# A change to a kernel

A Trainium2 kernel in raw Bass. Each change is traced through the code before it is run; then its result is given, and at the end why.

## The inputs

From the reference program:

~~~python
D_MODEL = 1024
BATCH = 1
SEQ = 512
DEPTH = 2
GRID_W = 64
HEAD_DIM = 64
BRANCH_WIDTH = 512
N_BRANCHES = 4
FOURIER_GROUPS = 8
FOURIER_GROUP_DIM = BRANCH_WIDTH // FOURIER_GROUPS
GQA_Q_HEADS = 8
GQA_KV_HEADS = 2
MLSTM_HEADS = 4
MLSTM_HEAD_DIM = BRANCH_WIDTH // MLSTM_HEADS
MLSTM_CHUNK = 128
DIFF_HEADS = 4
DIFF_QK_DIM = 64
DIFF_V_DIM = 2 * DIFF_QK_DIM
REL_BUCKETS = 32
REL_MAX_DIST = 128
Q_BLOCK = 128
D_FF = 2816
CONV_W = 3
ROPE_BASE = 10000.0
EPS = 1e-6
A_W = BRANCH_WIDTH
B_Q_W = GQA_Q_HEADS * HEAD_DIM
B_KV_W = GQA_KV_HEADS * HEAD_DIM
C_W = BRANCH_WIDTH
C_GATE_W = 4 * MLSTM_HEADS
D_QK_W = DIFF_HEADS * 2 * DIFF_QK_DIM
D_V_W = DIFF_HEADS * DIFF_V_DIM
GATE_W = N_BRANCHES * D_MODEL
SPLIT_WIDTHS = (A_W, B_Q_W, B_KV_W, B_KV_W, C_W, C_W, C_W, C_W, C_GATE_W, D_QK_W, D_QK_W, D_V_W, GATE_W)
IN_WIDTH = A_W + B_Q_W + 2 * B_KV_W + 4 * C_W + C_GATE_W + 2 * D_QK_W + D_V_W + GATE_W
F32 = jnp.float32
SC_WIDTH = 512
SC_TAPS = 3
DA_HEADS = 8
def setup_inputs(seed=0):
    out = dict(first_inputs(seed))
    for name, value in second_inputs(seed + 1).items():
        if name != "x":
            out[name + "_2"] = value
    return out
def setup_inputs(seed=0):
    import zlib
    import numpy as np
    out = dict(_drawn_inputs(seed))
    spreads = {}
    factors = {'qk_norm_g': 8.0,
     'mlstm_norm_g': 3.571,
     'b_cc_2': 3.967,
     'ln_cc_b_2': 7.27,
     'b_ffn_conv_2': 3.568}
    for name, (base, spread) in spreads.items():
        noise = np.random.default_rng([zlib.crc32(name.encode()), seed]).standard_normal(out[name].shape)
        drawn = base * np.exp(spread * noise) if base else spread * noise
        out[name] = __import__('jax').numpy.asarray(drawn.astype(out[name].dtype))
    for name, factor in factors.items():
        out[name] = (out[name] * factor).astype(out[name].dtype)
    return out
~~~

## The kernel

This version passes the check below. Parts that the changes do not touch are left out, as marked.

~~~python
from contextlib import ExitStack
import numpy as np
import concourse.bass as bass
from concourse import mybir
F32 = mybir.dt.float32
F32R = mybir.dt.float32r
ALU = mybir.AluOpType
ACT = mybir.ActivationFunctionType
AX_X = mybir.AxisListType.X
P = 128
S = 512
NT = S // P
D_MODEL = 1024
KT = D_MODEL // P
DEPTH = 2
EPS = 1e-6
HEAD_DIM = 64
WIDTH = 512
BT = WIDTH // P
D_FF = 2816
FT = D_FF // P
N_BRANCHES = 4
MLSTM_HEADS = 4
DIFF_HEADS = 4
DIL_HEADS = 8
# ... lines 26 to 28 left out
FAR = 3e38
# ... lines 30 to 35 left out
def column_plan():
# ... lines 37 to 46 left out
    plan, at = {}, 0
    for name, n in names:
        plan[name] = (at, n)
        at += n
    return plan, at
COLS, N_COLS = column_plan()
def lam_init(layer):
    return 0.8 - 0.6 * float(np.exp(-0.3 * layer))
class Counts:
# ... lines 56 to 58 left out
        self.table = self.dft = self.gates = self.ln = self.u = self.x = 0
    def copy(self):
        c = Counts()
        c.g, c.G, c.square, c.added, c.summed = self.g, self.G, self.square, self.added, self.summed
        c.stat, c.norm, c.vt, c.unit, c.head, c.group = self.stat, self.norm, self.vt, self.unit, self.head, self.group
        c.y, c.mix, c.merged, c.ffn, c.rope = self.y, self.mix, self.merged, self.ffn, self.rope
        c.fourier, c.table, c.dft, c.gates, c.ln = self.fourier, self.table, self.dft, self.gates, self.ln
        c.u, c.x = self.u, self.x
        return c
# ... lines 68 to 84 stand in the diff
GATE_B, GATE_C, XA = range(0, 4), range(4, 8), range(36, 40)
def plan_stages():
    stages = []
    n = Counts()
    def add(kind, **what):
# ... lines 90 to 100 stand in the diff
        n.added += 0 if on_pe else KT
        n.u += KT if split else 0
        add("stat", on_pe=on_pe)
# ... lines 104 to 134 stand in the diff
        weights("up", src, 2 * FT, KT, 2 * FT, w=w, b=b, causal=causal)
        n.ffn += FT
    add("refresh", gain="norm_mix0")
# ... lines 138 to 165 stand in the diff
        mix(l, 2)
        add("fourier")
        n.fourier += 4
# ... lines 169 to 174 left out
        weights("down", f"w_down{l}", 2 * KT, FT // 2, KT, gain=None if last else f"norm_mix{l + 1}",
                split=not last, residual=True)
        refreshed(not last)
    add("post_norm", gain="final_gain", next_gain="second0_0", source="x")
    n.x += KT
# ... lines 180 to 190 stand in the diff
            proj("w_in_odd", 0, range(0, 8))
            add("glu")
            proj("w_in_odd", 8, SECOND_QKV, taps=7 * 12)
# ... lines 194 to 202 left out
        refreshed(True, on_pe=True)
# ... lines 204 to 213 left out
def each(eng, n, body, first=0):
    k = (n - first) // 2
    par = first % 2
# ... lines 217 to 233 left out
def wait(eng, sem, value):
    if not isinstance(value, int) or value > 0:
        eng.wait_ge(sem, value)
def build_program(nc, dram, out):
    stages = plan_stages()
# ... lines 239 to 241 left out
    def sb(name, shape, dt=F32, at=None):
        size = int(np.prod(shape[1:])) * 4
        if at is None:
            at = top[0]
            top[0] = -(-(at + size) // 32) * 32
        assert at + size <= nc.sbuf_usable_end, (name, at + size, nc.sbuf_usable_end)
        return nc.alloc_sbuf_tensor_at(name, list(shape), dt, offset=at)
    TILE = S * 4
    with ctx:
        x = sb("x", [P, KT, S])
        u_at = top[0]
        u_hi = sb("u_hi", [P, KT, S], F32R)
        u_lo_at = top[0]
        u_lo = sb("u_lo", [P, KT, S], F32R)
# ... lines 256 to 260 left out
        arena = top[0]
        top[0] = arena + 2 * FT * TILE
        proj = sb("proj", [P, 2 * FT, S], at=arena)
        merged = sb("merged", [P, KT, S], at=arena)
# ... lines 265 to 270 stand in the diff
        v_at = arena + 16 * TILE
        v_tok = sb("v_tok", [P, NT, S], at=v_at)
        probs_t = sb("probs_t", [P, NT, S], at=v_at + NT * TILE)
# ... lines 274 to 293 left out
        wk = sb("wk", [P, 6, S])
# ... lines 295 to 299 left out
        small = sb("small", [P, 16])
        EPS_C, QG, DG, LAM, LSUM, LEXP, DSUM = 0, 1, 3, 5, 7, 11, 15
# ... lines 302 to 314 left out
        bank = [ctx.enter_context(nc.psum_tensor(f"bank{i}", [P, S], F32)) for i in range(8)]
        GATE, SMALL, TP, PV, SUM = 2, 3, 6, 7, 7
# ... lines 317 to 319 left out
        consts_in = sem("consts_in")
# ... lines 321 to 323 left out
        w_used = sem("w_used")
        acc_read = sem("acc_read")
# ... lines 326 to 344 left out
        n_sq = sem("n_sq")
        n_sum = sem("n_sum")
        n_std = sem("n_std")
        n_done = sem("n_done")
# ... lines 349 to 360 left out
        pv_read = sem("pv_read")
        y_hi_done = sem("y_hi_done")
# ... lines 363 to 384 left out
        lam_sum = sem("lam_sum")
        lam_exp = sem("lam_exp")
# ... lines 387 to 389 left out
        const_list = [(ident, "ident"), (pair_ones, "pair_ones"),
# ... lines 391 to 396 left out
        def col(name, k, tap=0, per=0):
            first = COLS[name][0] + tap * per
# ... lines 399 to 401 left out
        def unit_place(st, idx):
            return idx // NT, idx % NT
        def qkv_tiles(what, j):
# ... lines 405 to 411 stand in the diff
        CAUSAL = ("dilated", "stick")
        gemms = [s for s in stages if s.kind in ("proj", "mix", "out", "up", "down")]
        chunk_blocks = [s.blocks for s in gemms for _ in range(s.chunks)]
        block = ctx.enter_context(nc.Block())
        @block.sync
        def _(sp):
            half = KT // 2
            sp.dma_start(x[:, 0:half, :], dram["xT"][:, 0:half, :]).then_inc(x_in[0], 16)
            sp.dma_start(cols[:], dram["cols"]).then_inc(x_in[0], 16)
            sp.dma_start(ones[:], dram["ones"]).then_inc(x_in[0], 16)
            sp.dma_start(x[:, half:KT, :], dram["xT"][:, half:KT, :]).then_inc(x_in[1], 16)
            for st in gemms:
                n = st.blocks * P
                src = dram[st.src]
                def load(c, par):
                    g, slot = st.at.g + c, (st.at.g + par) % 2
# ... lines 428 to 435 left out
        def _(pool):
            pool.sem_inc(lo_done, 2)
            for st in gemms:
                n = st.blocks * P
                def low(c, par):
                    g, slot = st.at.g + c, (st.at.g + par) % 2
# ... lines 442 to 446 left out
        def _(pe):
            pe.sem_inc(w_used, 2)
            def products(acc, slot, block0, xs, first, last, ready=None):
                for k, (xh, xl) in enumerate(xs):
                    if ready:
                        pe.wait_ge(ready[0], ready[1] + k + 1)
                    at = slice((block0 + k) * P, (block0 + k + 1) * P)
                    wh, wl = w_hi[:, slot, at], w_lo[:, slot, at]
                    pe.matmul(acc, wh, xh, start=first and k == 0, stop=False)
                    pe.matmul(acc, wh, xl, start=False, stop=False)
                    mm = pe.matmul(acc, wl, xh, start=False, stop=last and k == len(xs) - 1)
# ... lines 458 to 464 stand in the diff
                pe.wait_ge(acc_read, st.at.G + c + 1)
                products(acc[:], slot, 0, xs, True, True, ready).then_inc(w_used, 1)
            def one_per_chunk(st, xs, ready):
                chunk(st, 0, 0, xs, ready)
                each(pe, st.chunks, lambda c, par: chunk(st, c, par, xs), first=1)
            def mix_chunk(st, c, par, ready=None):
                g, slot = st.at.g + c, (st.at.g + par) % 2
                pe.wait_ge(lo_done, g + 3)
# ... lines 473 to 479 stand in the diff
                        chunk(f, c, c % 2, us)
                    else:
                        mix_chunk(f, c, c % 2, (y_ready, f.at.y - BT) if c == 0 else None)
            def do_setup(st):
                pe.wait_ge(consts_in, ALL_CONSTS)
# ... lines 485 to 508 left out
            def do_mix(st):
                mix_chunk(st, 0, 0, (y_ready, st.at.y - BT))
                each(pe, st.chunks, lambda c, par: mix_chunk(st, c, par), first=1)
            def do_out(st):
# ... lines 513 to 516 left out
            def do_up(st):
                one_per_chunk(st, us, (u_ready, st.at.u - KT))
            def do_down(st):
                hs = tiles(h_hi, h_lo, FT)
                half = FT // 2
                def body(m, par, first=False):
                    acc = bank[(st.at.G + par) % 2]
                    pe.wait_ge(acc_read, st.at.G + m + 1)
                    for j in range(2):
                        slot = (st.at.g + j) % 2
                        pe.wait_ge(lo_done, st.at.g + 2 * m + j + 3)
                        products(acc[:], slot, 0, hs[half * j:half * (j + 1)], j == 0, j == 1,
                                 (h_ready, st.at.ffn - FT + half * j) if first else None).then_inc(w_used, 1)
                body(0, 0, True)
                each(pe, KT, body, first=1)
            def do_normed(st):
                sums = {"qk": pair_ones, "mlstm": ones, "diff": ones}[st.what]
                for i in range(len(st.tiles)):
                    q = st.at.norm + i
# ... lines 536 to 550 stand in the diff
                        mm = pe.transpose(bank[SMALL + i % 2][:, t * P:(t + 1) * P],
                                          proj[:, v, t * P:(t + 1) * P], ident[:])
                    mm.then_inc(vt_done, 1)
                pe.wait_ge(v_copied, st.at.vt + len(st.tiles))
# ... lines 555 to 560 stand in the diff
                                      decay[0:HEAD_DIM, t * P:(t + 1) * P], ident[0:HEAD_DIM, 0:HEAD_DIM])
                mm.then_inc(g_turned, 1)
                pe.wait_ge(g_copied, st.at.gates + 1)
            def do_units(st):
                what, total = st.what, st.heads * NT
                def cast(idx):
                    j, i = unit_place(st, idx)
                    if i == 0:
                        wait(pe, pre_ready, st.at.unit + idx)
# ... lines 570 to 601 left out
                def mixed(j):
# ... lines 603 to 608 left out
                    for t in range(NT):
                        lo = t * P if what in CAUSAL else 0
# ... lines 611 to 620 left out
                for idx in range(total + 1):
# ... lines 622 to 627 left out
                    else:
                        if idx + 2 < total:
                            scores(idx + 2)
                        filled(st, idx)
                    if idx < total:
# ... lines 633 to 638 stand in the diff
                def features(f):
                    wait(pe, pq_copied, 2 * (st.at.fourier + f))
                    for t in range(NT):
# ... lines 642 to 645 left out
                def tokens(f):
                    pe.wait_ge(pq_copied, 2 * (st.at.fourier + f + 1))
                    wait(pe, y_ready, st.at.y + f)
# ... lines 649 to 659 left out
            def do_layer_norm(st):
                for k in range(2):
                    pe.wait_ge(ln_in if k == 0 else ln_act, 4 if k == 0 else BT)
                    for t in range(BT):
                        mm = pe.matmul(bank[SMALL + k][:], ones[:], proj[:, t, :] if k == 0 else wk[:, t, :],
                                       start=t == 0, stop=t == BT - 1)
                    mm.then_inc(ln_sum, 1)
# ... lines 667 to 680 stand in the diff
                act.wait_ge(raw_in[slot], 8 * (g - slot) + 16)
                act.wait_ge(w_used, g + 1)
                act.activation(w_hi[:, slot, 0:n], w_raw[:, slot, 0:n], ACT.Copy).then_inc(hi_done, 1)
            def ahead(st, c, par, looped):
                g = st.at.g + c + 2
                slot = (st.at.g + par) % 2
# ... lines 687 to 690 left out
            def steps(st, body, per=1):
# ... lines 692 to 700 left out
            def split_u(k, gain):
                act.activation(tile(u_hi, k), tile(x, k), ACT.Copy, scale=col(gain, k)).then_inc(u_hi_done, 1)
            def tanh(st, c, par):
                gate = padded[:, par, 0:S]
                act.wait_ge(gate_ready, st.at.mix + c + 2)
                act.activation(gate, gate, ACT.Tanh, scale=0.5).then_inc(tanh_done, 1)
            def filled(st, idx):
                for f, c in st.fill.get(idx, ()):
                    if f.kind == "mix":
# ... lines 710 to 721 stand in the diff
                if st.kind == "refresh":
                    act.wait_ge(dve_step, 1)
                for k in range(KT):
# ... lines 725 to 730 left out
                    if k >= 2:
# ... lines 732 to 737 stand in the diff
            def do_stat(st):
                if st.on_pe:
# ... lines 740 to 742 left out
                act.activation(wk[:, 5, :], bank[SUM][:], ACT.Sqrt, scale=1.0 / D_MODEL, bias=small[:, EPS_C:EPS_C + 1])\
# ... lines 744 to 751 stand in the diff
                src = bass.AP(tensor=scratch.tensor, offset=P - 1, ap=[[n - 1, P], [P * n, heads], [1, width]])
                act.dma_start(table[:], src).then_inc(table_in, 16)
            def do_proj(st):
                steps(st, lambda c, par, looped: ahead(st, c, par, looped))
            def do_mix(st):
# ... lines 757 to 763 left out
            def residual(st, c, par):
                act.wait_ge(acc_read, st.at.G + c + 3)
                act.wait_ge(ss_added, st.at.added + c + 1)
                src = x if st.residual else out_out if st.kind == "out" else down_out
# ... lines 768 to 770 left out
            def do_out(st):
# ... lines 772 to 775 left out
            def do_down(st):
# ... lines 777 to 781 left out
            def do_up(st):
                gelu = ACT.Silu if st.causal else ACT.Gelu_apprx_tanh
                def body(f, par, looped):
# ... lines 785 to 789 left out
                    act.activation(tile(h_hi, f), wk[:, 4 + par, :], ACT.Copy).then_inc(h_hi_done, 1)
                steps(st, body, 2)
            def do_normed(st):
                dim = HEAD_DIM if st.what == "qk" else P
                act.wait_ge(acc_read, st.at.G + 2)
                wait(act, pv_read, st.at.group)
                wait(act, tp_done, st.at.unit)
# ... lines 797 to 814 stand in the diff
                for i in range(len(st.tiles)):
                    act.wait_ge(vt_done, st.at.vt + i + 1)
                    act.activation(v_tok[:, :, i * P:(i + 1) * P],
                                   bank[SMALL + i % 2][:].rearrange("p (t f) -> p t f", t=NT), ACT.Copy).then_inc(v_copied, 1)
            def do_gates(st):
                act.wait_ge(g_biased, st.at.gates + 1)
# ... lines 821 to 823 left out
                own.settle()
# ... lines 825 to 830 stand in the diff
            def do_units(st):
                what, total = st.what, st.heads * NT
                def weigh(idx):
# ... lines 834 to 847 left out
                    elif what == "mlstm":
                        spans = [slice(0, (i + 1) * P), slice(i * P, S)]
                        for d in range(2):
                            e = wk[:, 2 * b + d, spans[d]]
                            act.activation(e, e, ACT.Exp, bias=sc[:, 2 + d:3 + d])
                            ins = act.activation(sc[:, 4 + d:5 + d], decay_t[:, i, 32 * d + j:32 * d + j + 1], ACT.Exp,
                                                 scale=-1.0, bias=sc[:, 2 + d:3 + d])
# ... lines 855 to 875 left out
                for idx in range(total + 1):
# ... lines 877 to 880 left out
                    filled(st, idx)
            def do_dft(st):
# ... lines 883 to 889 stand in the diff
                        if st.at.ln:
                            act.wait_ge(ln_act, 2 * BT + 1)
                        else:
                            act.wait_ge(ya_ready, t + 1)
# ... lines 894 to 900 stand in the diff
                for f in range(BT + 1):
                    if f < BT:
                        for half in range(2):
                            act.wait_ge(pq_done, 2 * (st.at.fourier + f) + half + 1)
                            if f >= 2:
                                act.wait_ge(four_done, st.at.fourier + f - 1)
                            act.activation(wk[:, 2 * (f % 2) + half, :], bank[SMALL + half][:], ACT.Copy).then_inc(pq_copied, 1)
                    if f >= 1:
                        act.wait_ge(four_done, st.at.fourier + f)
# ... lines 910 to 914 left out
            def do_layer_norm(st):
                for t in range(BT):
                    act.wait_ge(ln_in, 4 + t + 1)
                    act.activation(wk[:, t, :], proj[:, t, :], ACT.Square).then_inc(ln_act, 1)
# ... lines 919 to 921 left out
                for t in range(BT):
                    act.wait_ge(ln_in, 8 + t + 1)
# ... lines 924 to 930 stand in the diff
                if st.kind in handlers and not st.inline:
                    handlers[st.kind](st)
        @block.vector
        def _(dve):
# ... lines 935 to 989 left out
            def proj_chunk(st, c, par, dst):
                dve.wait_ge(w_used, st.at.g + c + 3)
                TT(tile(proj, dst), bank[(st.at.G + par) % 2][:], rstd[:], ALU.mult).then_inc(acc_read, 1)
# ... lines 993 to 1009 left out
            def mix_gate(st, c, par):
                dve.wait_ge(gate_done, st.at.mix + c + 1)
                TT(padded[:, par, 0:S], bank[GATE][:], rstd[:], ALU.mult).then_inc(gate_ready, 1)
            def mix_branch(st, c, par):
                part = padded[:, par, 0:S]
                dve.wait_ge(tanh_done, st.at.mix + c + 1)
                dve.wait_ge(w_used, st.at.g + c + 3)
                into = tile(merged, c) if st.first_branch else part
                STT(into, part, 1.0, bank[(st.at.G + par) % 2][:], ALU.add, ALU.mult).then_inc(acc_read, 1)
                if st.first_branch:
                    return
                dve.wait_ge(acc_read, st.at.G + c + 3)
                if not st.last_branch:
                    TT(tile(merged, c), tile(merged, c), part, ALU.add).then_inc(dve_step, 1)
                    return
                TT(part, tile(merged, c), part, ALU.add).then_inc(mg_ready, 1)
                dve.wait_ge(mg_hi_done, st.at.merged + c + 1)
                STT(tile(mg_lo, c), part, 0.5, tile(mg_hi, c).bitcast(F32), ALU.mult, ALU.subtract).then_inc(mg_split, 1)
            def merged_written(st, chunks):
# ... lines 1029 to 1034 stand in the diff
                    mix_branch(st, c, par)
                each(dve, st.chunks, body)
                merged_written(st, st.chunks)
            def residual(st, c, par):
                acc = bank[(st.at.G + par) % 2]
                if st.residual:
                    TT(tile(x, c), tile(x, c), acc[:], ALU.add).then_inc(acc_read, 1)
                else:
                    dve.tensor_copy(tile(out_out if st.kind == "out" else down_out, c), acc[:]).then_inc(acc_read, 1)
# ... lines 1044 to 1046 left out
            def do_out(st):
# ... lines 1048 to 1052 left out
            def do_down(st):
# ... lines 1054 to 1058 left out
            def do_up(st):
# ... lines 1060 to 1084 left out
            def do_post_norm(st):
                src = {"out": out_out, "down": down_out, "x": x}[st.source]
                for k in range(KT + 2):
# ... lines 1088 to 1093 left out
                    if st.source != "x" and 1 <= k <= KT:
                        own.settle(1 if k < KT else 0)
                        TT(tile(x, k - 1), tile(x, k - 1), tile(src, k - 1), ALU.add).then_inc(x_ready, 1)
                    if not st.final and k >= 2:
                        split_u(k - 2, st.at.u + k - 2, st.next_gain)
            def do_normed(st):
                dve.wait_ge(acc_read, st.at.G + 2)
                l = st.layer
                for i, t in enumerate(st.tiles):
                    q = st.at.norm + i
                    r = wk[:, 4 + i % 2, :]
                    gain = {"qk": small[:, QG + l:QG + l + 1] if i < 4 else col(f"k_gain{l}", 0),
                            "mlstm": col(f"mlstm_gain{l}", i), "diff": small[:, DG + l:DG + l + 1]}[st.what]
                    dve.wait_ge(n_std, q + 1)
                    own.did(dve.reciprocal(r, wk[:, 2 + i % 2, :]))
                    own.settle()
                    if st.what == "mlstm":
                        own.did(STT(proj[:, t, :], proj[:, t, :], gain, r, ALU.mult, ALU.mult))
                        own.settle()
                        dve.wait_ge(o_gate, MLSTM_HEADS * l + i + 1)
# ... lines 1114 to 1119 stand in the diff
                    a, b = wk[:, 2 * (i % 2), :], wk[:, 2 * (i % 2) + 1, :]
                    own.did(TT(a, proj[:, t, :], cos[:], ALU.mult))
                    dve.wait_ge(rot_done, st.at.rope + i + 1)
# ... lines 1123 to 1128 stand in the diff
                TS(gates, gates, col(f"gate_bias{st.layer}", 0), None, ALU.add).then_inc(g_biased, 1)
                own.did(dve.memset(decay[0:HEAD_DIM, :], 0.0))
                dve.wait_ge(g_log, st.at.gates + 1)
                dve.wait_ge(g_biased, st.at.gates + 1)
# ... lines 1133 to 1139 left out
                own.did(dve.tensor_tensor_scan(decay[32:32 + H, ::-1], one[32:32 + H].to_broadcast([H, S]),
                                               log_f[32:32 + H, ::-1], 0.0, ALU.mult, ALU.add))
# ... lines 1142 to 1147 stand in the diff
                    dve.wait_ge(table_in, 16 * st.at.table)
                def pre(idx):
# ... lines 1150 to 1155 left out
                    wait(dve, probs_ready, n - 1)
# ... lines 1157 to 1160 left out
                    elif what == "diff":
                        for m in range(2):
                            ins = dve.tensor_tensor_reduce(
                                out=wk[:, 2 * b + m, :], in0=bank[2 + 2 * b + m][:], in1=diff_table[:, j, x0:x0 + S],
                                scale=-HEAD_DIM ** -0.5, scalar=FAR, op0=ALU.add, op1=ALU.min, accum_out=sc[:, m:m + 1])
# ... lines 1166 to 1183 left out
                def weights(idx):
# ... lines 1185 to 1203 left out
                    elif what == "mlstm":
                        past, future = wk[:, 2 * b, 0:w], wk[:, 2 * b + 1, i * P:S]
                        qk = bank[SMALL]
# ... lines 1207 to 1230 left out
                def copy_out(j):
                    group = st.at.group + j // st.per_group
# ... lines 1233 to 1252 stand in the diff
                    own.settle()
                pre(0)
                for idx in range(total + 2):
                    if idx + 1 < total:
# ... lines 1257 to 1276 stand in the diff
                    TT(y_lo[:, f, :], bank[PV][:], y_hi[:, f, :].bitcast(F32), ALU.subtract).then_inc(y_ready, 1)
            def even_conv(t):
# ... lines 1279 to 1295 left out
            def do_layer_norm(st):
# ... lines 1297 to 1358 left out
def lay_out(a):
# ... lines 1360 to 1363 left out
        at, n = COLS[name]
        cols[:, at:at + n] = np.asarray(v).reshape(n, P).T
    pair = np.concatenate([np.r_[HEAD_DIM * t:HEAD_DIM * (t + 1), HEAD_DIM * (4 + t):HEAD_DIM * (5 + t)] for t in range(4)])
    for l in range(DEPTH):
        w = a["w_in"][l]
        at = dict(zip("a bq bk bv cq ck cv co cg dq dk dv gates".split(),
                      np.cumsum([0, 512, 512, 128, 128, 512, 512, 512, 512, 16, 512, 512, 512])))
        cg = np.zeros((D_MODEL, P), np.float32)
        bias = np.zeros(P, np.float32)
        for part, gate in ((0, 1), (32, 3), (64, 0), (96, 2)):
# ... lines 1374 to 1380 stand in the diff
            gate = w[:, at["gates"] + n * D_MODEL:at["gates"] + (n + 1) * D_MODEL]
            wb = a["w_branch"][l, n]
# ... lines 1383 to 1385 left out
        for name, up, down in ((f"{l}", a["w_up"][l], a["w_down"][l]), (f"2_{l}", a["w_up_2"][l], a["w_down_2"][l])):
# ... lines 1387 to 1423 left out
    dram = {name: nc.dram_tensor(f"in_{name}", a.shape, F32, kind="ExternalInput").ap() for name, a in arrays.items()}
# ... lines 1425 to 1429 left out
~~~

## The check

Each version is built for the chip and then run in the instruction-level simulator with its race detector on. The run must end, and the outputs must be finite and agree with the reference within bounds. A version can fail by a data race, a semaphore race, a deadlock, NaN or inf, wrong values, a read of memory that it has not written, or a refusal by the build. The simulator fills memory that was never written with NaN and refuses most reads of bytes that still belong to an earlier tile.

## Change 1, to the kernel above

~~~diff
--- before.py
+++ after.py
@@ -68,17 +68,19 @@
 class Stage:
     def __init__(self, kind, at, src=None, chunks=0, blocks=0, first=0, dst=(), taps=0, what=None, tiles=(), layer=0,
                  heads=0, per_group=1, second=False, first_branch=False, last_branch=False, gain=None, next_gain=None,
-                 split=False, residual=False, w=None, b=None, causal=False, source=None, final=False, on_pe=False):
+                 split=False, residual=False, w=None, b=None, causal=False, source=None, final=False, on_pe=False,
+                 second_y=False, fresh=True, inline=False):
         self.kind, self.at, self.src, self.chunks, self.blocks, self.first = kind, at, src, chunks, blocks, first
         self.dst, self.taps, self.what, self.tiles, self.layer = list(dst), taps, what, list(tiles), layer
         self.heads, self.per_group, self.second = heads, per_group, second
         self.first_branch, self.last_branch, self.gain, self.next_gain = first_branch, last_branch, gain, next_gain
         self.split, self.residual, self.w, self.b, self.causal = split, residual, w, b, causal
         self.source, self.final, self.on_pe = source, final, on_pe
-        self.inline = False
+        self.second_y, self.fresh = second_y, fresh
+        self.inline = inline
         self.fill = {}
 D_QK, D_V = range(0, 8), range(24, 28)
-C_QKV, C_O, C_GATES = range(28, 40), range(24, 28), 40
+C_QK, C_V, C_O, C_GATES = range(28, 36), range(36, 40), range(24, 28), 40
 B_Q, B_K, B_V = range(36, 40), 42, 43
 A_IN = range(28, 32)
 SECOND_QKV = range(24, 36)
@@ -90,11 +92,23 @@
         st = Stage(kind, n.copy(), **what)
         stages.append(st)
         return st
+    queue = []
     def weights(kind, src, chunks, blocks, groups, first=0, **what):
+        assert not queue
         st = add(kind, src=src, chunks=chunks, blocks=blocks, first=first, **what)
         n.g += chunks
         n.G += groups
         return st
+    def queued(kind, src, chunks, blocks, first, **what):
+        st = add(kind, src=src, chunks=chunks, blocks=blocks, first=first, inline=True, **what)
+        st.at.g += len(queue)
+        st.at.G += len(queue)
+        queue.extend((st, c) for c in range(chunks))
+    def between(st, steps):
+        for step in steps:
+            st.fill.setdefault(step, []).append(queue.pop(0))
+            n.g += 1
+            n.G += 1
     def refreshed(split, on_pe=False):
         n.square += KT
         n.summed += KT if on_pe else 0
@@ -104,31 +118,31 @@
         n.stat += 1
     def proj(src, first, dst, taps=0):
         weights("proj", src, len(dst), KT, len(dst), first=first, dst=dst, taps=taps)
-    def normed(what, tiles, l):
-        add("normed", what=what, tiles=tiles, layer=l)
+    def queued_proj(src, first, dst):
+        queued("proj", src, len(dst), KT, first, dst=dst)
+    def normed(what, tiles, l, fill=()):
+        st = add("normed", what=what, tiles=tiles, layer=l)
         n.norm += len(tiles)
-    def vprep(tiles):
-        add("vprep", tiles=tiles)
+        between(st, fill)
+    def vprep(tiles, fresh=True):
+        add("vprep", tiles=tiles, fresh=fresh)
         n.vt += len(tiles)
-    def units(what, heads, per_group, l=0, fill=(), over=None, taps=0):
+    def units(what, heads, per_group, l=0, fill=0, over=None, taps=0):
         st = add("units", what=what, heads=heads, per_group=per_group, layer=l, taps=taps)
         n.unit += heads * NT
         n.head += heads
         n.group += heads // per_group
-        behind = len(stages)
-        for plan in fill:
-            plan()
-        work = []
-        for f in stages[behind:]:
-            f.inline = True
-            work += [(f, c) for c in range(f.chunks)]
-        for k in range(len(work)):
-            st.fill.setdefault(k * (over or heads * NT) // len(work), []).append(work[k])
-    def post(tiles, second=False):
-        add("post", tiles=tiles, second=second)
+        between(st, [k * (over or heads * NT) // fill for k in range(fill)])
+    def post(tiles, second=False, second_y=False, fill=()):
+        st = add("post", tiles=tiles, second=second, second_y=second_y)
         n.y += len(tiles)
-    def mix(l, b):
-        weights("mix", f"w_mix{l}", KT, KT + BT, KT, first=b * KT, first_branch=b == 0, last_branch=b == N_BRANCHES - 1)
+        between(st, fill)
+    def mix(l, b, plan=weights):
+        what = dict(first=b * KT, first_branch=b == 0, last_branch=b == N_BRANCHES - 1, second_y=b == 1)
+        if plan == weights:
+            weights("mix", f"w_mix{l}", KT, KT + BT, KT, **what)
+        else:
+            queued("mix", f"w_mix{l}", KT, KT + BT, **what)
         n.mix += KT
         n.merged += KT if b == N_BRANCHES - 1 else 0
     def up(src, w, b, causal):
@@ -138,28 +152,36 @@
     refreshed(True, on_pe=True)
     for l in range(DEPTH):
         w_in = f"w_in{l}"
+        before = n.g
         proj(w_in, 0, D_QK[:2])
         if l == 0:
             add("setup")
-        add("table", what="diff")
+        proj(w_in, 2, D_QK[2:])
+        add("table", what="diff", first=before)
         n.table += 1
-        proj(w_in, 2, D_QK[2:])
         proj(w_in, 8, D_V)
         vprep(D_V)
-        units("diff", DIFF_HEADS, 1, l, fill=[lambda: proj(w_in, 12, [*C_QKV, *C_O, C_GATES])])
-        normed("diff", D_QK[:4], l)
+        queued_proj(w_in, 12, [C_GATES, *C_V, *C_O, *C_QK])
+        units("diff", DIFF_HEADS, 1, l, fill=11)
+        vprep(C_V, fresh=False)
+        normed("diff", D_QK[:4], l, fill=range(4))
+        gates = add("gates", layer=l)
+        n.gates += 1
+        between(gates, [0, 0])
         post(D_QK[:4])
-        add("gates", layer=l)
-        n.gates += 1
-        vprep(C_QKV[8:])
-        units("mlstm", MLSTM_HEADS, 1, l, fill=[lambda: mix(l, 0), lambda: proj(w_in, 29, [*B_Q, B_K, B_V])])
-        normed("mlstm", C_QKV[:4], l)
-        post(C_QKV[:4])
-        normed("qk", [*B_Q, B_K], l)
-        add("rope", tiles=[*B_Q, B_K])
+        queued_proj(w_in, 29, [*B_Q, B_K, B_V])
+        mix(l, 0, queued)
+        units("mlstm", MLSTM_HEADS, 1, l, fill=8)
+        normed("mlstm", C_QK[:4], l, fill=[0, 2])
+        post(C_QK[:4], second_y=True, fill=[0])
+        normed("qk", [*B_Q, B_K], l, fill=[0, 2])
+        rope = add("rope", tiles=[*B_Q, B_K])
         n.rope += 5
+        between(rope, [1])
         vprep([B_V])
-        units("gqa", 8, 2, l, fill=[lambda: mix(l, 1), lambda: proj(w_in, 35, A_IN)])
+        mix(l, 1, queued)
+        queued_proj(w_in, 35, A_IN)
+        units("gqa", 8, 2, l, fill=12)
         add("dft")
         n.dft += 1
         post(B_Q)
@@ -180,11 +202,12 @@
     refreshed(True, on_pe=True)
     for l in range(DEPTH):
         if l == 0:
-            add("table", what="dilated")
+            add("table", what="dilated", first=n.g)
             n.table += 1
             proj("w_in_even", 12, SECOND_QKV)
             vprep(SECOND_QKV[8:])
-            units("dilated", DIL_HEADS, 2, fill=[lambda: proj("w_in_even", 0, [*GATE_B, *GATE_C, *XA])], over=24)
+            queued_proj("w_in_even", 0, [*GATE_B, *GATE_C, *XA])
+            units("dilated", DIL_HEADS, 2, fill=12, over=24)
             post([*GATE_B, *SECOND_QKV[:4]], True)
             weights("out", "w_out_even", KT, KT, KT)
         else:
@@ -265,6 +288,8 @@
         y_at = arena + KT * TILE
         y_hi = sb("y_hi", [P, BT, S], F32R, at=y_at)
         y_lo = sb("y_lo", [P, BT, S], F32R, at=y_at + BT * TILE)
+        y2_hi = sb("y2_hi", [P, BT, S], F32R, at=arena + 32 * TILE)
+        y2_lo = sb("y2_lo", [P, BT, S], F32R, at=arena + 24 * TILE)
         diff_table = sb("diff_table", [P, DIFF_HEADS, 2 * S - P], at=y_at)
         dil_table = sb("dil_table", [P, DIL_HEADS, S], at=y_at)
         cc_in = sb("cc_in", [P, BT, PAD], at=y_at)
@@ -405,7 +430,7 @@
             if what == "diff":
                 return D_QK[j], D_QK[DIFF_HEADS + j], None, slice(P * j, P * j + P)
             if what == "mlstm":
-                return C_QKV[j], C_QKV[MLSTM_HEADS + j], slice(0, P), slice(P * j, P * j + P)
+                return C_QK[j], C_QK[MLSTM_HEADS + j], slice(0, P), slice(P * j, P * j + P)
             if what == "gqa":
                 return B_Q[j // 2], B_K, head_rows(j), head_rows(j)
             return SECOND_QKV[j // 2], SECOND_QKV[BT + j // 2], head_rows(j), slice(HEAD_DIM * j, HEAD_DIM * j + HEAD_DIM)
@@ -458,7 +483,7 @@
                 return mm
             def tiles(hi, lo, n):
                 return [(hi[:, k, :], lo[:, k, :]) for k in range(n)]
-            us, ys = tiles(u_hi, u_lo, KT), tiles(y_hi, y_lo, BT)
+            us, ys, ys2 = tiles(u_hi, u_lo, KT), tiles(y_hi, y_lo, BT), tiles(y2_hi, y2_lo, BT)
             def chunk(st, c, par, xs, ready=None):
                 g, slot, acc = st.at.g + c, (st.at.g + par) % 2, bank[(st.at.G + par) % 2]
                 pe.wait_ge(lo_done, g + 3)
@@ -473,7 +498,8 @@
                 pe.wait_ge(gate_ready, st.at.mix + c + 1)
                 products(bank[GATE][:], slot, 0, us, True, True).then_inc(gate_done, 1)
                 pe.wait_ge(acc_read, st.at.G + c + 1)
-                products(bank[(st.at.G + par) % 2][:], slot, KT, ys, True, True, ready).then_inc(w_used, 1)
+                products(bank[(st.at.G + par) % 2][:], slot, KT, ys2 if st.second_y else ys, True, True,
+                         ready).then_inc(w_used, 1)
             def filled(st, idx):
                 for f, c in st.fill.get(idx, ()):
                     if f.kind == "proj":
@@ -536,15 +562,18 @@
                     pe.wait_ge(n_sq, q + 1)
                     wait(pe, n_std, q - 1)
                     pe.matmul(bank[SMALL + i % 2][:], sums[:], wk[:, i % 2, :], start=True, stop=True).then_inc(n_sum, 1)
+                    filled(st, i)
                 pe.wait_ge(n_std, st.at.norm + len(st.tiles))
             def do_rope(st):
                 pe.wait_ge(n_done, st.at.norm)
                 for i, t in enumerate(st.tiles):
                     wait(pe, rope_done, st.at.rope + i - 1)
                     pe.matmul(bank[SMALL + i % 2][:], rot[:], proj[:, t, :], start=True, stop=True).then_inc(rot_done, 1)
+                    filled(st, i)
                 pe.wait_ge(rope_done, st.at.rope + len(st.tiles))
             def do_vprep(st):
-                pe.wait_ge(acc_read, st.at.G + 2)
+                if st.fresh:
+                    pe.wait_ge(acc_read, st.at.G + 2)
                 for i, v in enumerate(st.tiles):
                     wait(pe, v_copied, st.at.vt + i - 1)
                     for t in range(NT):
@@ -555,6 +584,7 @@
             def do_gates(st):
                 pe.wait_ge(g_biased, st.at.gates + 1)
                 pe.matmul(bank[SMALL][0:HEAD_DIM, :], shift[:], proj[:, C_GATES, :], start=True, stop=True).then_inc(g_moved, 1)
+                filled(st, 0)
                 pe.wait_ge(g_scan, st.at.gates + 1)
                 for t in range(NT):
                     mm = pe.transpose(bank[SMALL + 1][:, t * HEAD_DIM:(t + 1) * HEAD_DIM],
@@ -633,6 +663,9 @@
                         turn(idx)
                     if idx >= 1 and idx % NT == 0:
                         mixed(idx // NT - 1)
+            def do_post(st):
+                for k in range(len(st.tiles)):
+                    filled(st, k)
             def do_fourier(st):
                 pe.wait_ge(acc_read, st.at.G + 2)
                 pe.wait_ge(dft_in, 16 * st.at.dft)
@@ -667,14 +700,12 @@
                 pe.wait_ge(ln_act, BT + 1)
             handlers = dict(setup=do_setup, refresh=do_norm, post_norm=do_norm, stat=do_stat, proj=do_proj, mix=do_mix,
                             out=do_out, up=do_up, down=do_down, normed=do_normed, rope=do_rope, vprep=do_vprep,
-                            gates=do_gates, units=do_units, fourier=do_fourier, layer_norm=do_layer_norm)
+                            gates=do_gates, units=do_units, post=do_post, fourier=do_fourier, layer_norm=do_layer_norm)
             for st in stages:
                 if st.kind in handlers and not st.inline:
                     handlers[st.kind](st)
         @block.scalar
         def _(act):
-            for dst, name in const_list:
-                act.dma_start(dst if isinstance(dst, bass.AP) else dst[:], dram[name]).then_inc(consts_in, 16)
             own = Steps(act, act_step)
             def high(g, slot, blocks):
                 n = blocks * P
@@ -710,12 +741,12 @@
                         tanh(f, c, c % 2)
                     ahead(f, c, c % 2, False)
             def do_setup(st):
+                act.wait_ge(lam_sum, 1)
+                act.activation(small[:, LEXP:LEXP + 4], small[:, LSUM:LSUM + 4], ACT.Exp).then_inc(lam_exp, 1)
                 act.wait_ge(bias_vecs, 1)
                 for scratch, vec, heads, n in ((diff_scratch, vec_diff, DIFF_HEADS, 2 * S), (dil_scratch, vec_dil, DIL_HEADS, 640)):
                     rows = vec[:].rearrange("h (a n) -> h a n", a=1).to_broadcast([heads, P, n])
                     act.dma_start(scratch, rows).then_inc(bias_out, 16)
-                act.wait_ge(lam_sum, 1)
-                act.activation(small[:, LEXP:LEXP + 4], small[:, LSUM:LSUM + 4], ACT.Exp).then_inc(lam_exp, 1)
             def do_norm(st):
                 if st.final:
                     return
@@ -732,6 +763,9 @@
                         act.wait_ge(sq_summed, st.at.summed + k - 1)
                     act.activation(wk[:, k % 2, :], tile(x, k), ACT.Square).then_inc(sq_done, 1)
                     split_u(k, st.next_gain or st.gain)
+                    if st.kind == "refresh" and k == 0:
+                        for dst, name in const_list:
+                            act.dma_start(dst if isinstance(dst, bass.AP) else dst[:], dram[name]).then_inc(consts_in, 16)
                     if st.kind == "refresh" and k in (KT // 2, KT // 2 + 2):
                         g = (k - KT // 2) // 2
                         high(g, g, chunk_blocks[g])
@@ -744,8 +778,7 @@
                    .then_inc(std_ready, 1)
             def do_table(st):
                 act.wait_ge(bias_out, 32)
-                if st.at.g:
-                    act.wait_ge(w_used, st.at.g + 2 - (2 if st.what == "diff" else 0))
+                wait(act, w_used, st.first + 2 if st.first else 0)
                 heads, width, scratch, table = ((DIFF_HEADS, 2 * S - P, diff_scratch, diff_table) if st.what == "diff"
                                                 else (DIL_HEADS, S, dil_scratch, dil_table))
                 n = scratch.shape[2]
@@ -797,18 +830,23 @@
                 if st.what == "mlstm":
                     for h in range(MLSTM_HEADS):
                         act.activation(proj[:, C_O[h], :], proj[:, C_O[h], :], ACT.Sigmoid).then_inc(o_gate, 1)
-                for i in range(len(st.tiles) + 1):
+                def square(i):
+                    act.activation(wk[:, i % 2, :], proj[:, st.tiles[i], :], ACT.Square).then_inc(n_sq, 1)
+                square(0)
+                square(1)
+                for i in range(len(st.tiles)):
                     q = st.at.norm + i
-                    if i < len(st.tiles):
-                        if i >= 2:
-                            act.wait_ge(n_sum, q - 1)
-                        act.activation(wk[:, i % 2, :], proj[:, st.tiles[i], :], ACT.Square).then_inc(n_sq, 1)
-                    if i >= 1:
-                        act.wait_ge(n_sum, q)
-                        if i >= 3:
-                            act.wait_ge(n_done, q - 2)
-                        act.activation(wk[:, 2 + (i - 1) % 2, :], bank[SMALL + (i - 1) % 2][:], ACT.Sqrt, scale=1.0 / dim,
-                                       bias=small[:, EPS_C:EPS_C + 1]).then_inc(n_std, 1)
+                    act.wait_ge(n_sum, q + 1)
+                    if i >= 2:
+                        act.wait_ge(n_done, q - 1)
+                    act.activation(wk[:, 2 + i % 2, :], bank[SMALL + i % 2][:], ACT.Sqrt, scale=1.0 / dim,
+                                   bias=small[:, EPS_C:EPS_C + 1]).then_inc(n_std, 1)
+                    if i + 2 < len(st.tiles):
+                        square(i + 2)
+                    filled(st, i)
+            def do_rope(st):
+                for i in range(len(st.tiles)):
+                    filled(st, i)
             def do_vprep(st):
                 wait(act, pv_done, st.at.head)
                 wait(act, four_done, st.at.fourier)
@@ -825,6 +863,7 @@
                 own.did(act.activation(buf, buf, ACT.Exp, scale=-1.0))
                 own.settle()
                 act.activation(buf, buf, ACT.Ln, bias=1.0).then_inc(g_log, 1)
+                filled(st, 0)
                 act.wait_ge(g_turned, st.at.gates + 1)
                 act.activation(decay_t[:], bank[SMALL + 1][:, 0:NT * HEAD_DIM].rearrange("p (t f) -> p t f", t=NT), ACT.Copy)\
                    .then_inc(g_copied, 1)
@@ -883,7 +922,9 @@
                 act.wait_ge(pv_done, st.at.head)
                 act.dma_start(dft_seq[:], dram["dft_seq"]).then_inc(dft_in, 16)
             def do_post(st):
-                wait(act, w_used, st.at.g + 2)
+                if not st.second_y:
+                    wait(act, w_used, st.at.g + 2)
+                hi = u_hi if st.second else y2_hi if st.second_y else y_hi
                 for k, t in enumerate(st.tiles):
                     y = st.at.y + k
                     if st.second and t < BT:
@@ -894,7 +935,8 @@
                     else:
                         act.wait_ge(pv_read, st.at.group)
                         wait(act, n_done, st.at.norm)
-                    act.activation((u_hi if st.second else y_hi)[:, k, :], proj[:, t, :], ACT.Copy).then_inc(y_hi_done, 1)
+                    act.activation(hi[:, k, :], proj[:, t, :], ACT.Copy).then_inc(y_hi_done, 1)
+                    filled(st, k)
             def do_fourier(st):
                 act.wait_ge(w_used, st.at.g + 2)
                 act.wait_ge(acc_read, st.at.G + 2)
@@ -924,7 +966,8 @@
                     act.activation(proj[:, t, :], proj[:, t, :], ACT.Silu, scale=col("ln_g", t), bias=col("ln_b", t))\
                        .then_inc(ln_act, 1)
             handlers = dict(setup=do_setup, refresh=do_norm, post_norm=do_norm, stat=do_stat, table=do_table, proj=do_proj,
-                            mix=do_mix, out=do_out, down=do_down, up=do_up, normed=do_normed, vprep=do_vprep,
+                            mix=do_mix, out=do_out, down=do_down, up=do_up, normed=do_normed, rope=do_rope,
+                            vprep=do_vprep,
                             gates=do_gates, units=do_units, dft=do_dft, post=do_post, fourier=do_fourier, glu=do_glu,
                             layer_norm=do_layer_norm)
             for st in stages:
@@ -1029,6 +1072,22 @@
                 if not st.first_branch and not st.last_branch:
                     own.count += chunks
                     own.settle()
+            open_mix = []
+            def filled(st, idx):
+                def add_branch():
+                    f, c = open_mix.pop()
+                    mix_branch(f, c, c % 2)
+                    merged_written(f, 1)
+                for f, c in st.fill.get(idx, ()):
+                    if open_mix:
+                        add_branch()
+                    if f.kind == "proj":
+                        proj_chunk(f, c, c % 2, f.dst[c])
+                    else:
+                        mix_gate(f, c, c % 2)
+                        open_mix.append((f, c))
+                if open_mix and idx == max(st.fill) and open_mix[0][1] == KT - 1:
+                    add_branch()
             def do_mix(st):
                 def body(c, par):
                     mix_gate(st, c, par)
@@ -1114,6 +1173,7 @@
                         TT(proj[:, t, :], proj[:, t, :], proj[:, C_O[i], :], ALU.mult).then_inc(n_done, 1)
                     else:
                         STT(proj[:, t, :], proj[:, t, :], gain, r, ALU.mult, ALU.mult).then_inc(n_done, 1)
+                    filled(st, i)
             def do_rope(st):
                 dve.wait_ge(n_done, st.at.norm)
                 for i, t in enumerate(st.tiles):
@@ -1123,6 +1183,7 @@
                     own.did(TT(b, bank[SMALL + i % 2][:], sin[:], ALU.mult))
                     own.settle()
                     TT(proj[:, t, :], a, b, ALU.add).then_inc(rope_done, 1)
+                    filled(st, i)
             def do_gates(st):
                 dve.wait_ge(acc_read, st.at.G + 2)
                 gates = proj[:, C_GATES, :]
@@ -1142,6 +1203,7 @@
                 own.settle()
                 dve.wait_ge(g_moved, st.at.gates + 1)
                 TT(c_rows[0:HEAD_DIM, :], bank[SMALL][0:HEAD_DIM, :], decay[0:HEAD_DIM, :], ALU.subtract).then_inc(g_scan, 1)
+                filled(st, 0)
             def do_units(st):
                 what, total = st.what, st.heads * NT
                 if what in ("diff", "dilated"):
@@ -1233,20 +1295,6 @@
                     qt = qkv_tiles(what, j)[0]
                     dve.wait_ge(pv_done, st.at.head + j + 1)
                     dve.tensor_copy(proj[:, qt, :], bank[PV][:]).then_inc(pv_read, 1)
-                open_mix = []
-                def add_branch():
-                    f, c = open_mix.pop()
-                    mix_branch(f, c, c % 2)
-                    merged_written(f, 1)
-                def filled(idx):
-                    for f, c in st.fill.get(idx, ()):
-                        if open_mix:
-                            add_branch()
-                        if f.kind == "proj":
-                            proj_chunk(f, c, c % 2, f.dst[c])
-                        else:
-                            mix_gate(f, c, c % 2)
-                            open_mix.append((f, c))
                 done = CC_TAPS * BT - st.taps
                 if what == "stick":
                     own.did(dve.memset(suffix[:, :, S:S + 1], 1.0))
@@ -1257,20 +1305,19 @@
                         pre(idx + 1)
                     if idx < total:
                         weights(idx)
-                        filled(idx)
+                        filled(st, idx)
                         if st.taps:
                             conv_taps(done + st.taps * idx // total, done + st.taps * (idx + 1) // total)
                         if what == "dilated" and idx >= total - BT:
                             even_conv(idx - (total - BT))
                     if idx >= 2 and (idx - 1) % (NT * st.per_group) == 0:
                         copy_out((idx - 1) // NT - 1)
-                if open_mix:
-                    add_branch()
             def do_post(st):
                 for k, t in enumerate(st.tiles):
-                    hi, lo = (u_hi, u_lo) if st.second else (y_hi, y_lo)
+                    hi, lo = (u_hi, u_lo) if st.second else (y2_hi, y2_lo) if st.second_y else (y_hi, y_lo)
                     dve.wait_ge(y_hi_done, st.at.y + k + 1)
                     TT(lo[:, k, :], proj[:, t, :], hi[:, k, :].bitcast(F32), ALU.subtract).then_inc(y_ready, 1)
+                    filled(st, k)
             def do_fourier(st):
                 for f in range(BT):
                     dve.wait_ge(y_hi_done, st.at.y + f + 1)
@@ -1374,7 +1421,7 @@
             cg[:, part:part + MLSTM_HEADS] = w[:, at["cg"] + MLSTM_HEADS * gate:at["cg"] + MLSTM_HEADS * (gate + 1)]
             bias[part:part + MLSTM_HEADS] = a["mlstm_gate_bias"][l, gate]
         d[f"w_in{l}"] = blocks_of(np.concatenate(
-            [w[:, at["dq"]:at["gates"]], w[:, at["cq"]:at["cg"]], cg, w[:, at["bq"] + pair], w[:, at["bk"]:at["cq"]],
+            [w[:, at["dq"]:at["gates"]], cg, w[:, at["cv"]:at["cg"]], w[:, at["cq"]:at["cv"]], w[:, at["bq"] + pair], w[:, at["bk"]:at["cq"]],
              w[:, at["a"]:at["bq"]]], 1)).reshape(-1, P, KT * P)
         mixes = []
         for n in (3, 2, 1, 0):
~~~

### Trace

1. Hunks in order.
 - `Stage` gains `second_y`, `fresh` and `inline`; `C_QKV` splits into `C_QK` = 28..35 and `C_V` = 36..39.
 - The planner gains one FIFO `queue`. `queued` sets `at.g`/`at.G` ahead by the queue length; `between` pops items into a stage's `fill` and raises `n.g`, `n.G`.
 - Fills now also sit in normed, post, gates and rope stages.
 - `table` moves and carries `first`; `vprep(C_V, fresh=False)` comes early.
 - New `y2_hi` (arena tiles 32..35) and `y2_lo` (tiles 24..27).
 - PE: `ys2`, fills in normed, rope, gates and post, conditional `acc_read` wait in vprep.
 - ACT: constant DMAs move into refresh, `lam_exp` moves up, the normed loop is reshaped, fills are added.
 - DVE: `open_mix`/`filled` leave `do_units` and become shared; the flush at the end of units goes away.
 - Host: the `w_in` column order changes.

2. Queue arithmetic. `w_in` from block 12 now holds cg, then cv and co, then cq and ck. The destination list `[C_GATES, *C_V, *C_O, *C_QK]` is 1+4+4+8 = 17, matching that order. Fills are 11 (diff units) + 4 (normed) + 2 (gates) = 17. The second queue has 6 projection chunks and 8 mix chunks = 14; fills are 8+2+1+2+1 = 14. The third has 8+4 = 12, filled by 12. `assert not queue` holds each time.

3. Table. For layer 0, `before` = 0, so the wait has value 0 and only `bias_out` matters. For layer 1, `w_used >= before + 2` covers all weights used before the layer. The table is 4*896*4 = 14336 bytes, or 7 tiles from tile 8, clear of `D_QK` 0..7 and `D_V` 24..27. Its new place after the `D_QK` projections hurts nothing.

4. Does `vprep(C_V, fresh=False)` read unwritten projections? `C_V` is chunks 1..4 of the queued projection. PE has issued chunk 10, which executed `pe.wait_ge(acc_read, st.at.G + c + 1)` = G+11. The starting credit needs a value. Chunk c on two banks must wait for chunk c-2, and after its own read `mix_branch` waits `st.at.G + c + 3`; both fit a credit of 2. The increment itself is in omitted lines. With it, G+11 means chunks 0..8 are read, so `C_V` is written. ACT overwrites `v_tok` only after `wait(act, pv_done, st.at.head)`.

5. ACT normed reshaping. Square i+2 follows Sqrt i, which waited `n_sum >= q+1`, so PE has read wk slot i%2. Sqrt i for i ≥ 2 waits `n_done >= q-1`, meaning item i-2 is finished, the same count as the old i-1 form. With 4 or 5 tiles, squares 0, 1, then 2.. up to the last are all issued. Consistent.

6. Diff normed and gates fills carry projections. On DVE `proj_chunk` increments `acc_read` immediately. For gates, the two chunks at index 0 are 15 and 16. PE's chunk 16 waits for chunk 14's read, which was done at the last index of normed. PE issues both before `g_scan`; DVE raises `g_scan` before its fill. ACT's fill follows `g_log`, which DVE needs earlier. No cycle there.

7. Mlstm units, `fill=8`, total 16. The steps are k*16//8 = 0, 2, 4, ..., 14. Items at steps 0..10 are the six B projections; step 12 is (mix, 0) and step 14 is (mix, 1). Let G0 be `n.G` entering this stage; afterwards `n.G` = G0+8.
 - DVE before step 12: `acc_read` = 2+G0+6.
 - Step 12: `open_mix` is empty, `mix_gate(f, 0, 0)`, append. `acc_read` is unchanged.
 - The flush test: `idx == max(st.fill)` compares 12 with 14, false.
 - Step 14: `add_branch()` finishes chunk 0, whose STT increments `acc_read` to G0+9. Then `mix_gate(f, 1, 1)` and append (f, 1).
 - The flush test: idx is 14 = max, but `open_mix[0][1] == KT - 1` is 1 == 7, false. Chunk 1 stays open.
 - The old closing `if open_mix: add_branch()` at the end of `do_units` is removed.

8. What does the next DVE stage wait for? The next stage is `normed("mlstm", C_QK[:4], l, fill=[0, 2])`. `add` copies the counts before `between`, so its `st.at.G` = G0+8. DVE's `do_normed` begins with the unchanged `dve.wait_ge(acc_read, st.at.G + 2)`, so it needs G0+10. The count stands at G0+9.
 The missing increment is chunk 1's `.then_inc(acc_read, 1)` in `mix_branch`. That sits on the same vector queue behind this wait: `add_branch()` runs in `filled(st, 0)`, after the first item's arithmetic.

9. Can another engine supply it? Every printed increment of `acc_read` (`proj_chunk`, `mix_branch`, `residual`) is a DVE instruction, one per chunk consumed. PE's chunk 1 products raise `w_used`, not `acc_read`. ACT's `do_normed` also stops on `act.wait_ge(acc_read, st.at.G + 2)`, the same G0+10. The Trainium skill's overview page describes engines synchronising only through semaphores, and its TensorE page gives the vector engine a strict FIFO queue, so nothing later can slip ahead to free it. Could the credit be 3? Then PE's first wait for a reused bank would admit a chunk while the previous contents were unread. The `st.at.G + 2` waits are also written for two, so 2 is the reading the printed lines support.

10. The same imbalance would recur at the qk normed, where mix chunk 4 is open after post. There the DVE wait again includes an unread group. Rope closes the last chunk correctly, since c = 7 at index 1.

11. Remaining places. `y2_lo` covers `C_O`, dead once mlstm normed has raised `n_done`; `y2_hi` covers the K half of `C_QK`, dead after units; both lie inside the 44-tile arena. `A_IN` (28..31) is written in gqa units after post has read those tiles. The constant DMAs are issued during refresh, and PE's setup waits `ALL_CONSTS`. The `lam_sum` swap depends on DVE setup lines that are left out.

12. Weighing: nothing found before layer 0's mlstm stage fails. There DVE waits for an increment that its own later instruction makes, with ACT parked on the same value. PE then stalls for squares that ACT never issues. This is independent of schedule and ends in a hang, ahead of any value comparison. The forecast is a deadlock.

Verdict before the run: it deadlocks (chance of passing: 4 in 100).

### Result

The version deadlocked.

~~~text
DeadlockException: Deadlock detected!
simulate(): machine quiescent with 6 timeline(s) still parked — deadlock:
  Core 0: DVE waits for an instruction of its own.
  The program has branches, so an instruction said to be still to come may never run.
  Core 0: DVE is stuck at I-15331 (EventSemaphore, just before kernel.py:1167): acc_read (Sem108) is 38 and must be >= 39. DVE I-15340 (TensorScalarPtr, kernel.py:1061) would add 1, but comes 6 instructions after this wait, on the same engine; 135 more instructions would add to it.
  Core 0: PE is stuck at I-3075 (EventSemaphore, just before kernel.py:564): n_sq (Sem128) is 4 and must be >= 5. ACT I-11455 (Activation, kernel.py:834) would add 1, but comes 6 instructions after I-11450, where ACT is stuck; 21 more instructions would add to it.
  Core 0: PL is stuck at I-1173 (TensorTensor, kernel.py:468): hi_done (Sem105) is 39 and must be >= 40. ACT I-11464 (Activation, kernel.py:714) would add 1, but comes 14 instructions after I-11450, where ACT is stuck; 188 more instructions would add to it.
  Core 0: SP is stuck at I-19308 (FusedRegOps, just before kernel.py:454): lo_done (Sem106) is 41 and must be >= 42. PL I-1173 (TensorTensor, kernel.py:468) adds 1 on each pass of its loop, and PL is stuck in that loop at I-1173; 62 more instructions would add to it.
  Core 0: ACT is stuck at I-11450 (EventSemaphore, just before kernel.py:832): acc_read (Sem108) is 38 and must be >= 39. DVE I-15340 (TensorScalarPtr, kernel.py:1061) would add 1, but comes 6 instructions after I-15331, where DVE is stuck; 135 more instructions would add to it.
~~~

## Trying a fix

Steps 7, 8 and 10 hold: `acc_read` is 38, and DVE's normed wait for 39 precedes the open mix chunk's own increment. Every filled stage must close its last mix chunk; dropping the `KT - 1` condition also covers the later post before the qk normed.

~~~diff
--- before.py
+++ after.py
@@ -1087,5 +1087,5 @@
                         mix_gate(f, c, c % 2)
                         open_mix.append((f, c))
-                if open_mix and idx == max(st.fill) and open_mix[0][1] == KT - 1:
+                if open_mix and idx == max(st.fill):
                     add_branch()
             def do_mix(st):
~~~

The last fill of mlstm units, both normed stages and post now finishes its mix chunk, so `acc_read` reaches `st.at.G + 2` before the next wait. DVE now also waits for `tanh_done` and `w_used` inside that fill; PE and ACT likely reach their matching fills without later DVE work. The remaining risk is a race on `y2_hi`, `y2_lo` or `padded` that the deadlock hid. A pass is more likely than not. Chance of passing: 77 in 100.

The patched version passed the check.

The pass confirms that no wait now stands before its own increment; the patched version was not run on a chip. The patch cures the fault. The sentence "Every filled stage must close its last mix chunk" asks for too much: with the entry waits kept, only chunks 1 and 4 had to close beside chunk 7, which rope already closed, since `post` after the mlstm normed and rope after the qk normed open without an `acc_read` wait. The patch gives up the deferral of chunks 1, 3, 4 and 6. "likely reach" leans on left-out lines.

## Why change 1 failed

A wait at a stage's entry that counts every group before the stage can be met only if none of the counted increments depends on work that comes after the wait. Where the waiting engine makes the increments itself, they must all come before the wait in its own order. The rule comes from the code and the message. Before the change `do_units` ended with `if open_mix: add_branch()`, and no other kind of stage carried a fill. The Trainium skill calls the VectorE queue strict FIFO, so a chip would hang too (not run).

The trace in hindsight. Steps 7 and 8 decided it. Step 9's reading of the credit as 2 rested on a left-out line; the printed 38 agrees with it. Step 10's second imbalance, chunk 4 open at the qk normed, was real in the code but never reached; the patched version closes that chunk in post. Step 11 left the `lam_sum` order open; the patched version's pass suggests that it holds in the simulator.

To carry over. When a change lets a deferred consumer stay open across a stage boundary, recount each later stage's entry wait on that semaphore, and check that the missing increment is neither behind the wait on the same engine nor on another engine that needs work from behind the wait.
